# A change to a kernel

A Trainium2 kernel in raw Bass. Each change is traced through the code before it is run; then its result is given, and at the end why.

## The inputs

From the reference program:

~~~python
D_MODEL = 1024
BATCH = 1
SEQ = 256
DEPTH = 2
CHUNK = 64
N_MIXERS = 2
N_LAYERS_A = (DEPTH + N_MIXERS - 1) // N_MIXERS
N_LAYERS_B = DEPTH // N_MIXERS
CONV_A_WIDTH = 31
CONV_B_WIDTH = 3
N_GROUPS = 4
EXPERTS_PER_GROUP = 8
N_EXPERTS = N_GROUPS * EXPERTS_PER_GROUP
TOP_K = 2
D_EXPERT = D_MODEL // 2
ROUTE_BLOCK = 128
ALPHA = (2.0 * DEPTH) ** 0.25
BETA = (8.0 * DEPTH) ** -0.25
LN_EPS = 1e-5
HEAD_DIM = 64
ROPE_THETA = 10000.0
A_HEADS = 8
A_CONFIGS = ((128, 1), (512, 4), (2048, 16))
B_HEADS = 8
B_KV_HEADS = 2
B_WINDOW = 128
C_HEADS = 8
IDX_HEADS = 8
IDX_DIM = 64
TOPK_MAX = 256
QUERY_BLOCK = 128
BAND_BLOCK = 128
D_FF = 2816
DN_ALPHA = (2 * DEPTH) ** 0.25
DN_BETA = (8 * DEPTH) ** -0.25
A_W = A_HEADS * HEAD_DIM
B_QW = B_HEADS * HEAD_DIM
B_KW = B_KV_HEADS * HEAD_DIM
C_W = C_HEADS * HEAD_DIM
D_IN = sum(IN_SIZES)
_drawn_inputs = setup_inputs
def setup_inputs(seed=0):
    out = dict(first_inputs(seed))
    for name, value in second_inputs(seed + 1).items():
        if name != "x":
            out[name + "_2"] = value
    return out
def setup_inputs(seed=0):
    import zlib
    import numpy as np
    out = dict(_drawn_inputs(seed))
    spreads = {}
    factors = {'a_b_in': 6.142,
     'a_b_dw': 4.054,
     'a_ln_g': 15.743,
     'a_ln_b': 15.8,
     'a_b_out': 8.837,
     'r_b_group': 11.284,
     'r_b_expert': 7.376,
     'sink_b_2': 23.839,
     'mix_ln_b': 2.694,
     'ffn_ln_g': 2.783,
     'ffn_ln_b': 2.968}
    for name, (base, spread) in spreads.items():
        noise = np.random.default_rng([zlib.crc32(name.encode()), seed]).standard_normal(out[name].shape)
        drawn = base * np.exp(spread * noise) if base else spread * noise
        out[name] = __import__('jax').numpy.asarray(drawn.astype(out[name].dtype))
    for name, factor in factors.items():
        out[name] = (out[name] * factor).astype(out[name].dtype)
    return out
~~~

## The kernel

This version passes the check below. Parts that the changes do not touch are left out, as marked.

~~~python
from contextlib import ExitStack
import numpy as np
import concourse.bass as bass
from concourse import mybir
F32 = mybir.dt.float32
F32R = mybir.dt.float32r
U32 = mybir.dt.uint32
I32 = mybir.dt.int32
ALU = mybir.AluOpType
ACT = mybir.ActivationFunctionType
AX = mybir.AxisListType.X
P = 128
T = 256
D = 1024
KC = 8
E = 32
F = 512
DFF = 2816
DEPTH = 2
ALPHA = (2.0 * DEPTH) ** 0.25
EPS = 1e-5
NEG = -1e30
GONE = -3e38
# ... lines 24 to 30 stand in the diff
NCONST = 2113
CAP = 64
TWO_PI = 2.0 * np.pi
def split_const(value, parts, bits):
    out, rest = [], float(value)
    for _ in range(parts - 1):
        e = np.floor(np.log2(abs(rest))) + 1
        q = 2.0 ** (e - bits)
        c = np.floor(rest / q) * q
        out.append(float(c))
        rest -= c
    return out + [float(np.float32(rest))]
# ... lines 43 to 68 left out
class Queue:
    def __init__(self, sem):
        self.sem, self.n, self.ops, self.seen = sem, 0, [], {}
    def wait(self, *tokens):
        for tok in tokens:
            if tok is None:
                continue
            if isinstance(tok, list):
                self.wait(*tok)
                continue
            sem, v = tok
            if self.seen.get(id(sem), 0) < v:
                self.seen[id(sem)] = v
                self.ops.append(lambda e, sem=sem, v=v: e.wait_ge(sem, v))
    def do(self, fn, *waits, mark=True):
        self.wait(*waits)
        if not mark:
            self.ops.append(fn)
            return None
        self.n += 1
        self.ops.append(lambda e, fn=fn: fn(e).then_inc(self.sem, 1))
        return (self.sem, self.n)
    def dma(self, out, in_, sem, *waits):
        self.wait(*waits)
        self.ops.append(lambda e: e.dma_start(out, in_).then_inc(sem[0], 16))
# ... lines 94 to 98 left out
def program(nc, I, out):
    with ExitStack() as ctx:
# ... lines 101 to 105 left out
        order = []
        fences = []
        script(nc, I, out, keep, order, fences, True)
        queues = script(nc, I, out, keep, order, fences, False)
        blk = ctx.enter_context(nc.Block())
        for on, q in zip((blk.sync, blk.tensor, blk.vector, blk.scalar, blk.gpsimd), queues):
            on(lambda e, q=q: q.emit(e))
def script(nc, I, out, keep, order, keep_fences, learning):
    if True:
        sb = lambda name, shape, dt=F32: keep(name, lambda: nc.sbuf_tensor(name, shape, dt))
        sem = lambda name: keep("sem_" + name, lambda: nc.semaphore(name))
        dsem = lambda name: [sem(name), 0]
        PE, V, S, G, SP = (Queue(sem(n)) for n in ("pe", "ve", "ac", "po", "sy"))
        const = sb("const", [P, NCONST])
        ident = const[:, C_ID:C_ID + P]
        perm = const[:, C_PERM:C_PERM + P]
        ones = sb("ones", [P, P])
        ring = sb("ring", [P, NSLOT, SLOT])
        ring_sem = [dsem(f"r{i}") for i in range(NSLOT)]
        xa = sb("xa", [P, 2, D])
# ... lines 126 to 132 stand in the diff
        cols = sb("cols", [P, 5, P])
        mcol = sb("mcol", [P, 2, 48])
        ab = sb("ab", [P, 4, KC])
        gb = sb("gb", [P, D])
        lnp = sb("lnp", [P, 2, D])
        cos = sb("cos", [P, T])
        sin = sb("sin", [P, T])
        small = sb("small", [P, 512])
        arena = sb("arena", [P, AREA])
        YB = [keep(f"y{i}", lambda i=i: nc.psum_tensor(f"y{i}", [P, 512], F32)) for i in range(4)]
        WB = [keep(f"w{i}", lambda i=i: nc.psum_tensor(f"w{i}", [P, 512], F32)) for i in range(4)]
        y_read = [None] * 4
        w_read = [None] * 4
        w_next = [0]
        def bank():
            i = w_next[0] % 4
            w_next[0] += 1
            PE.wait(w_read[i])
            return i, WB[i]
        def area(off, *shape):
            n = int(np.prod(shape))
            assert off + n <= AREA, (off, shape)
            a = arena[:, off:off + n]
            if len(shape) == 1:
                return a
            names = "abcd"[:len(shape)]
            return a.rearrange(f"p ({' '.join(names)}) -> p {' '.join(names)}",
                               **{k: s for k, s in zip(names, shape)})
        released = []
        ln_plan = []
        def piece(*parts):
# ... lines 164 to 169 left out
            released.append(None)
            if n >= NSLOT:
                assert released[n - NSLOT] is not None, n
                SP.wait(released[n - NSLOT])
            for view, src in parts:
                tok = SP.dma(view(ring[:, s, :]), src, ring_sem[s])
            return n, ring[:, s, :], tok
        def block(src, k, n):
            view = lambda r: r[:, 0:k * n].rearrange("p (k n) -> p k n", k=k)
            i, r, tok = piece((view, src.rearrange("(k p) n -> p k n", p=P)))
            return i, view(r), tok
        unit_pe = [None] * UNITS
        unit_at = [0]
        low_by = [V]
        beside = ([], 5), ([], 12)
        unit_made = []
        unit_piece = {}
        fences = keep_fences
        def make_unit(i):
            key, src, k, n, cut, shape, last = order[i]
            if key not in unit_piece:
                unit_piece[key] = block(src, k, n)
            ni, w, tok = unit_piece[key]
            s = i % UNITS
            m = int(np.prod(shape))
            names = "abcd"[:len(shape)]
            vw = lambda j: wsp[:, s, j, 0:m].rearrange(f"p ({' '.join(names)}) -> p {' '.join(names)}",
                                                       **{c: z for c, z in zip(names, shape)})
            src_ = cut(w)
            th = S.do(lambda e: e.copy(vw(0), src_), tok, unit_pe[s])
            tl = low_by[0].do(lambda e: e.tensor_tensor(vw(1), src_, vw(0).bitcast(F32), ALU.subtract), th, unit_pe[s])
            for todo, rate in beside:
                for _ in range(rate):
                    if todo:
                        todo.pop(0)()
            if last:
# ... lines 206 to 223 stand in the diff
            return PE.do(lambda e: e.matmul(o, l, r, start=start, stop=stop, **kw), mark=mark)
        def tr(o, i, idn, mark=False):
            return PE.do(lambda e: e.transpose(o, i, idn), mark=mark)
        t_ones = G.do(lambda e: e.memset(ones[:, :], 1.0))
        nhalf = small[:, 0:1]
        t_nh = G.do(lambda e: e.memset(nhalf, -0.5))
        vrows = area(5000, 5, P)
# ... lines 231 to 234 left out
        def put(tile, at, name, ap, n):
            rows[name] = tile * P + at
            return (G if tile else SP).dma(vrows[at:at + n, tile, :], ap, s_v[tile])
# ... lines 238 to 255 left out
        bias = area(9472, 2, 3, 512)
        mrow = area(12544, 512)
        s_ab = dsem("s_ab")
        t_ab = [None]
# ... lines 260 to 279 left out
        posi = area(8192, T).bitcast(I32)
        s_p = dsem("s_p")
        t_p = G.dma(posi, I["positions_2"].to_broadcast([P, T]), s_p)
        PE.wait(t_const, t_ones, t0)
        wi, b = bank()
        tk = tr(b[:, 0:nv[0]], vrows[0:nv[0], 0, :], const[0:nv[0], 0:nv[0]], mark=True)
        t_col0 = V.do(lambda e, b=b: e.tensor_copy(cols[:, 0, 0:nv[0]], b[:, 0:nv[0]]), tk)
        w_read[wi] = t_col0
        def other_cols():
            wi, b = bank()
            PE.wait(t1, t2, t3, t4)
            for j in range(1, 5):
                tk = tr(b[:, (j - 1) * P:(j - 1) * P + nv[j]], vrows[0:nv[j], j, :], const[0:nv[j], 0:nv[j]], mark=(j == 4))
            for j in range(1, 5):
                tv = V.do(lambda e, j=j: e.tensor_copy(cols[:, j, 0:nv[j]], b[:, (j - 1) * P:(j - 1) * P + nv[j]]), tk)
            w_read[wi] = tv
        flat = cols[:, :, :].rearrange("p a b -> p (a b)")
        col = lambda name, i: flat[:, rows[name] + i:rows[name] + i + 1]
        colr = lambda name, i, n: flat[:, rows[name] + i:rows[name] + i + n]
# ... lines 299 to 305 stand in the diff
        t_x = S.dma(xa[:, :, :], x_ap, s_x)
        for l in range(2):
            for g in range(4):
                src = I["ada_b"][l:l + 1, :].rearrange("o (c g n) -> o g c n", c=3, g=4)[:, g, :, :]
                t_ab[0] = S.dma(bias[32 * g:32 * g + 32, l, :, :], src.to_broadcast([32, 3, 512]), s_ab)
        mod_done = {}
        jobs = []
        def ada(l, cb):
            b = YB[0]
            for kc in range(KC):
                n, w, tok = piece((lambda r: r, I["ada_w"][l, kc * P:(kc + 1) * P, cb * 2048:(cb + 1) * 2048]))
                PE.wait(tok, t_ca[0])
                if kc == 0:
                    PE.wait(y_read[0])
                for g in range(4):
                    tk = mm(b[32 * g:32 * g + 32, :], cact[:, kc, :], w[:, g * 512:(g + 1) * 512],
                            kc == 0, kc == KC - 1, mark=(g == 3))
                released[n] = tk
                if kc < KC - 1:
# ... lines 325 to 337 left out
            src = b[:, :].rearrange("p (j g r) -> p j g r", j=4, g=4)[:, :, :, 0]
            dst = mcol[:, l, cb * 16:(cb + 1) * 16].rearrange("p (g j) -> p j g", g=4)
# ... lines 340 to 349 left out
        def ada_inputs():
            for g in range(4):
                src = I["ada_b"][1:2, :].rearrange("o (c g n) -> o g c n", c=3, g=4)[:, g, :, :]
                t_ab[0] = S.dma(bias[32 * g:32 * g + 32, 1, :, :], src.to_broadcast([32, 3, 512]), s_ab,
                                *[(q.sem, q.n) for q in (PE, V, S, G)])
            t_ca[0] = V.do(lambda e: e.tensor_copy(cact, ca.unsqueeze(2).to_broadcast([P, KC, 32])),
                           *[(q.sem, q.n) for q in (PE, V, S, G)])
        def spread(l, which, *waits):
            PE.wait(mod_done[("row", l, which)])
            for h in range(2):
                wi, b = bank()
                p = 64 * which + 32 * h
                tk = mm(b[:, :], ones[p:p + 1, :], grow[p:p + 1, l, :], True, True, mark=True)
                tv = V.do(lambda e, b=b, h=h: e.tensor_scalar(gb[:, h * 512:(h + 1) * 512], b[:, :], 1.0, None, ALU.add), tk)
                w_read[wi] = tv
# ... lines 365 to 367 left out
        def fold(gcol, bcol, l, sc, sh, *waits):
            if sc is None:
                V.do(lambda e: e.tensor_copy(ab[:, 0, :], gcol), *waits)
                return V.do(lambda e: e.tensor_copy(ab[:, 1, :], bcol))
            t = V.do(lambda e: e.tensor_scalar(ab[:, 2, :], mvec(l, sc), 1.0, None, ALU.add), *waits)
            if gcol is None:
                V.do(lambda e: e.tensor_copy(ab[:, 0, :], ab[:, 2, :]), t)
                return V.do(lambda e: e.tensor_copy(ab[:, 1, :], mvec(l, sh)))
# ... lines 376 to 412 stand in the diff
        rs = small[:, 76:78]
        s_ln = dsem("s_ln")
        s_o = dsem("s_o")
        lnp_free = [None]
        t_ln = [None]
        xa_tok = [t_x]
        def load_ln(gsrc, bsrc, last=False):
            def load():
                SP.dma(lnp[:, 0, :], gsrc.to_broadcast([P, D]), s_ln, lnp_free[0])
                t_ln[0] = SP.dma(lnp[:, 1, :], bsrc.to_broadcast([P, D]), s_ln)
# ... lines 423 to 453 stand in the diff
                    tg = G.do(lambda e, t=t: e.tensor_tensor(xa[:, t, :], xa[:, t, :], lnp[:, 1, :], ALU.add), tg)
                lnp_free[0] = tg
                xa_tok[0] = tg
            return tx, rest
# ... lines 458 to 492 stand in the diff
        t_rope, t_sink = [], []
        def rotary_tables():
            ang = area(7424, T)
            kq = area(7680, T)
            red = area(7936, T)
            V.do(lambda e: e.tensor_copy(ang, posi), t_p)
            tk = V.do(lambda e: e.tensor_scalar(red, ang, const[:, C_INV:C_INV + 1], None, ALU.mult), (V.sem, V.n), t_const)
            magic = 1.5 * 2.0 ** 23
            tk = V.do(lambda e: e.tensor_scalar(kq, red, float(np.float32(1 / TWO_PI)), magic, ALU.mult, ALU.add), tk)
# ... lines 502 to 504 left out
            tk = V.do(lambda e: e.tensor_scalar(red, red, float(np.float32(3.1415925)), float(np.float32(-3.1415925)), ALU.min, ALU.max), tk)
            ta = S.do(lambda e: e.activation(sin[:, :], red, ACT.Sin), tk)
            ta = S.do(lambda e: e.activation(cos[:, :], red, ACT.Sin, scale=0.5), tk)
            tk = V.do(lambda e: e.tensor_tensor(cos[:, :], cos[:, :], cos[:, :], ALU.mult), ta)
            t_rope.append(V.do(lambda e: e.tensor_scalar(cos[:, :], cos[:, :], -2.0, 1.0, ALU.mult, ALU.add), tk))
            tk = V.do(lambda e: e.tensor_copy(sink[:, :, :, 0], sinkr[:, :].rearrange("p (l h) -> p l h", l=2)), t_m)
            t_sink.append(V.do(lambda e: e.tensor_copy(sink[:, :, :, 1], sinkr[:, :].rearrange("p (l h) -> p l h", l=2)), t_m))
        def mixer_a(t_h):
# ... lines 513 to 523 left out
            def tap(Q, j, f):
                if Q is G:
                    if j == 0:
                        t_acc[f] = S.do(lambda e: e.activation(acc[:, f, :], uT[:, f, 0:T], ACT.Identity,
                                                               bias=col("a_b_dw", f), scale=dw(0, f)), tu[f], tz)
# ... lines 529 to 542 left out
            for f in range(KC):
# ... lines 544 to 548 left out
                ts = S.do(lambda e, b=b, f=f, r=r: e.activation(tmp[:, r, :], b[:, T:2 * T], ACT.Sigmoid,
                                                                bias=col("a_b_in", 8 + f)), tk, tmp_rd[r])
# ... lines 551 to 565 left out
            t_free = tk
# ... lines 567 to 581 left out
            for t in range(2):
                for f in range(KC):
                    tk = mm(b[:, t:t + 1], sq[:, f, t * P:(t + 1) * P], ones[:, 0:1], f == 0, f == KC - 1,
                            mark=(f == KC - 1))
# ... lines 586 to 588 left out
            tg = G.do(lambda e: e.tensor_tensor(rsd, var, nhalf.to_broadcast([P, 2]), ALU.pow), tv, t_nh)
            wi, b = bank()
            PE.wait(tg)
            for t in range(2):
                ts = mm(b[:, t * P:(t + 1) * P], rsd[:, t:t + 1].to_broadcast([P, P]), ident, True, True, mark=(t == 1))
            tg = V.do(lambda e, b=b: e.tensor_copy(tmp[:, 1, :], b[:, 0:T]), ts)
            w_read[wi] = tg
            tzs = []
            for f in range(KC):
                tv = V.do(lambda e, f=f: e.tensor_tensor(acc[:, f, :], acc[:, f, :], tmp[:, 1, :], ALU.mult), tg)
                ts = S.do(lambda e, f=f: e.activation(sq[:, f, :], acc[:, f, :], ACT.Silu, bias=col("a_ln_b", f),
                                                      scale=col("a_ln_g", f)), tv, tk)
                tzs.append(split(hh[:, f, :], hl[:, f, :], sq[:, f, :], ts, t_free))
            for t in range(2):
                for h in range(2):
                    PE.wait(y_read[2 * t + h], t_m)
                    mm(YB[2 * t + h][:, :], ones[0:1, :], bout[:, h * 512:(h + 1) * 512], True, False)
            return out_rows("a_out", I["a_w_out"][0], tzs, started=True)
        def mixer_b(t_h):
# ... lines 608 to 614 left out
            src = I["b_w_in"][0]
            for f in range(KC):
# ... lines 617 to 634 left out
                tzf.append(V.do(lambda e, f=f: e.tensor_tensor(zT[:, f, :], zT[:, f, :], gbT[:, f, :], ALU.mult), tv, ta))
                ada_steps(1)
            ada_steps(8)
            tzs = [split(hh[:, f, :], hl[:, f, :], zT[:, f, :], tzf[f], tk) for f in range(KC)]
            return out_rows("b_out", I["b_w_out"][0], tzs)
        def moe(l, t_h):
            lg = area(0, 2, 40)
            m8 = area(80, 2, 2, 8)
            ix = area(112, 2, 2, 8).bitcast(U32)
            sc = area(144, 2, 8)
            ef = area(160, 2, 32)
            oh = area(224, 2, 2, 32)
            pen = area(352, 2, 32)
            cum = area(416, 2, 32)
            rk = area(480, 4)
            slot = area(484, 4)
            sg = area(488, 4, 4)
            jk = area(504, 4, 32)
            oo = area(632, 2, 32)
# ... lines 654 to 662 stand in the diff
            wrl = wsp[:, 2, 1, 0:288].rearrange("p (k n) -> p k n", k=KC)
            unit_all = [x for x in unit_pe]
            th = V.do(lambda e: e.tensor_copy(wrh, wr[:, l, :, :]), t_m, *unit_all)
            twr = V.do(lambda e: e.tensor_tensor(wrl, wr[:, l, :, :], wrh.bitcast(F32), ALU.subtract), th)
            wi, b = bank()
            PE.wait(t_m, t_ones, twr, *t_h)
            for t in range(2):
                o = b[:, 64 * t:64 * t + 36]
                for kc in range(KC):
                    for i, (a, z) in enumerate(((hh, wrh), (hl, wrh), (hh, wrl))):
                        mm(o, a[:, kc, t * P:(t + 1) * P], z[:, kc, :], kc == 0 and i == 0, False)
                tk = mm(o, ones[0:1, :], rb[:, l, :], False, True, mark=True)
# ... lines 675 to 678 left out
            w_read[wi] = tv
# ... lines 680 to 756 left out
            def gather(g, kc):
# ... lines 758 to 767 left out
                else:
                    tv = S.do(lambda e, b=b: e.activation(xg[:, u, kc, :], b[:, :], ACT.Identity, bias=ab[:, 1, kc:kc + 1],
                                                          scale=ab[:, 0, kc:kc + 1]), tk, x_done.get(g - 2))
# ... lines 771 to 775 left out
            def up(e_):
# ... lines 777 to 779 left out
                for h in range(4):
                    vw = lambda r, q: r.rearrange("p (k u n) -> p k u n", k=2, u=2)[:, :, q, :]
                    n, r, tok = piece(*[(lambda r, q=q: vw(r, q),
                                         I[nm][l, e_, 256 * h:256 * h + 256, :].rearrange("(k p) n -> p k n", p=P))
                                        for q, nm in enumerate(("e_w_gate", "e_w_up"))])
                    PE.wait(tok)
                    r4 = r.rearrange("p (k u n) -> p k u n", k=2, u=2)
                    for k in range(2):
                        kc = 2 * h + k
# ... lines 789 to 818 left out
            def down(e_):
                i = e_ % 2
                wi, b = bank()
                PE.wait(he_t[e_])
                for h in range(2):
                    n, w, tok = block(I["e_w_down"][l, e_, 256 * h:256 * h + 256, :], 2, D)
                    PE.wait(tok)
                    for c in range(2):
                        for dh in range(2):
                            tk = mm(b[64 * dh:64 * dh + 64, :], he[:, i, c, h, :], w[:, c, 512 * dh:512 * dh + 512],
                                    h == 0 and c == 0, h == 1 and c == 1, mark=(c == 1 and dh == 1))
                    released[n] = tk
                he_rd[i] = tk
                pr = (e_ // 2) % 2
                p0 = 64 * i
                for dh in range(2):
                    Q, nm = (S, "copy") if e_ % 2 else (V, "tensor_copy")
                    o = ye[p0:p0 + 64, pr, dh, :]
                    src = b[64 * dh:64 * dh + 64, :]
                    if e_ % 2:
                        tv = S.do(lambda e, o=o, src=src: e.copy(o, src), tk, ye_rd[pr])
                    else:
                        tv = V.do(lambda e, o=o, src=src: e.tensor_copy(o, src), tk, ye_rd[pr])
                w_read[wi] = tv
                ye_t[e_] = tv
            def combine(p):
                i = p % 2
                PE.wait(ye_t[2 * p], ye_t[2 * p + 1], ct_t[p])
                for t in range(2):
                    for dh in range(2):
                        if p == 0:
                            PE.wait(y_read[2 * t + dh])
                        tk = mm(YB[2 * t + dh][:, :], ct[:, i, t * P:(t + 1) * P], ye[:, i, dh, :], p == 0, p == E // 2 - 1,
                                mark=(dh == 1))
                    if t == 0:
                        tk0 = tk
                ye_rd[i] = ct_rd[i] = tk
                return [tk0, tk]
            choose(0)
# ... lines 858 to 864 stand in the diff
                if 1 <= e_ <= E:
                    down(e_ - 1)
                if e_ % 2 == 1 and e_ >= 3:
                    tk = combine((e_ - 3) // 2)
                if e_ < E:
                    turn(e_)
                    g = e_ // 8 + 1
# ... lines 872 to 875 left out
            late(l, t_blk, Sg, Cg, xg, hd, he, ye, ct, sc)
            for i in range(UNITS):
                unit_pe[i] = tk[1]
            fences.append(len(order)) if learning else None
            return tk
        def late(l, t_blk, Sg, Cg, xg, hd, he, ye, ct, sc):
            before = [(q.sem, q.n) for q in (PE, V, S, G)]
            pe, ve, ac = (Queue(x) for x in late_sems[:3])
# ... lines 884 to 890 left out
            def loads(e):
                x = at[id(e)]
                n = 0
                for h in range(4):
                    dst = ring[:, h, :].rearrange("p (k u n) -> p k u n", k=2, u=2)
                    for q, nm in enumerate(("e_w_gate", "e_w_up")):
                        src = I[nm][l].rearrange("e (h k p) n -> p h e k n", h=4, p=P)[:, h, bass.ds(x, 1), :, :]
                        e.dma_start(dst[:, :, q, :], src[:, 0, :, :]).then_inc(late_dma, 16)
                for h in range(2):
                    dst = ring[:, 4 + h, :].rearrange("p (k n) -> p k n", k=2)
                    src = I["e_w_down"][l].rearrange("e (h k p) n -> p h e k n", h=2, p=P)[:, h, bass.ds(x, 1), :, :]
                    e.dma_start(dst, src[:, 0, :, :]).then_inc(late_dma, 16)
# ... lines 903 to 907 left out
            for t in range(2):
                ve.do(lambda e, t=t: e.tensor_scalar(C1[:, t, :], io, sl(t, 0), sc[:, t, 5:6], ALU.is_equal, ALU.mult))
                tv = ve.do(lambda e, t=t: e.tensor_scalar(tmp1, io, sl(t, 1), sc[:, t, 6:7], ALU.is_equal, ALU.mult),
                           (ve.sem, ve.n))
# ... lines 912 to 955 left out
            def walk(q, who, body):
                def run(e):
                    e.wait_ge(*t_blk)
                    any_ = e.value_load(blk_n[0:1, 0:1], min_val=0, max_val=1)
                    with e.If(any_ != 0):
                        for tok in before:
                            e.wait_ge(*tok)
                        with e.Fori(0, 3) as r:
                            with e.Fori(0, E) as x:
# ... lines 965 to 970 left out
                                with e.If(here != 0):
                                    at[id(e)] = x
                                    body(e)
                                    if who is None:
                                        e.wait_ge(late_in, 4)
                                        for s_ in late_sems[:3] + [late_dma, late_in]:
                                            e.sem_clear(s_)
                                        for s_ in late_go:
                                            e.sem_inc(s_, 1)
                                    else:
                                        e.drain().then_inc(late_in, 1)
                                        e.wait_ge(late_go[who], 1)
                                        e.sem_clear(late_go[who])
                q.ops.append(run)
            walk(SP, None, loads)
            walk(PE, 0, pe.emit)
            walk(V, 1, ve.emit)
            walk(S, 2, ac.emit)
# ... lines 989 to 1003 stand in the diff
                proj(b[:, 0:T], cunit(name, win, 256 * j, q), t_h)
                tk = proj(b[:, T:2 * T], cunit(name, win, DFF + 256 * j, q), t_h)
                r = k % 4
                ts = S.do(lambda e, b=b, r=r: e.activation(hid[:, r, :], b[:, 0:T], ACT.Silu), tk, hrd[r])
                tv = V.do(lambda e, b=b, r=r: e.tensor_tensor(hid[:, r, :], b[:, T:2 * T], hid[:, r, :], ALU.mult), ts)
# ... lines 1009 to 1017 stand in the diff
            def take(*shape):
                nonlocal o
                a = area(o, *shape)
                o += int(np.prod(shape))
                return a
            qA, qB = take(4, T), take(4, T)
            kA, kB = take(4, T), take(2, T)
# ... lines 1025 to 1033 left out
            mT = vv[:, :, :].rearrange("p a (b t) -> p (a b) t", t=T)
            oh = zsp[:, :, 0, :]
# ... lines 1036 to 1038 left out
            def rope(src, dst, scale, tk, wi, *waits):
# ... lines 1040 to 1046 left out
                tg = G.do(lambda e, r=r: e.tensor_tensor(rot[:, r, :], raw[:, r, :], cos[:, :], ALU.mult), ta, t_rope, rot_rd[r])
                raw_rd[r] = [tg, tp]
                tv = V.do(lambda e, b=b: e.tensor_tensor(dst, b[:, 0:T], sin[:, :], ALU.mult), tp, t_rope, *waits)
# ... lines 1050 to 1059 left out
            def later(key, b, dst, scale, tk, wi, *waits):
                flush()
                pend.append((key, lambda: tok_of.__setitem__(key, rope(b[:, 0:T], dst, scale, tk, wi, *waits))))
            def feat_chunk(c0, f, dst, key, scale, *waits):
# ... lines 1064 to 1066 left out
                later(key, b, dst[:, f, :], scale, tk, wi, *waits)
            def dup(piece_, c0, dst, key, last, *waits):
# ... lines 1069 to 1071 left out
                later(key, b, dst, 1.0, tk, wi, *waits)
            def tokmajor(piece_, c0, n, dst, last, *waits):
                u = unit(*piece_, lambda w: w[:, :, c0:c0 + n], (KC, n), last)
                wi, b = bank()
                for t in range(2):
                    for kc in range(KC):
                        PE.wait(t_h[kc])
# ... lines 1079 to 1083 left out
                tv = V.do(lambda e, b=b: e.tensor_copy(dst, b[:, :].rearrange("p (t n) -> p t n", t=2)[:, :, 0:n]), tk, *waits)
# ... lines 1085 to 1088 left out
            def gate(bi, f):
# ... lines 1090 to 1143 left out
            last = [tv, tv]
# ... lines 1145 to 1157 left out
            def heads(qq, kk, mask, t_mask, vsl, t_v, t_qk, fill, sinks=None):
# ... lines 1159 to 1163 left out
                def scores(j):
# ... lines 1165 to 1167 left out
                    tkk, banks = [], []
                    for q in range(2):
                        p = 64 * q
                        wi, b = bank()
                        PE.wait(*[tok_of[key] for key in t_qk])
# ... lines 1173 to 1194 left out
                    if sinks is not None:
# ... lines 1196 to 1198 left out
                        ts = V.do(lambda e: e.tensor_tensor(dn, dn, t4, ALU.add), te, ts)
# ... lines 1200 to 1202 left out
                    for q in range(2):
                        for t, (a, z) in enumerate(SEG):
                            tg = G.do(lambda e, a=a, z=z, r=2 * u + q, i=2 * q + t: e.tensor_scalar(
# ... lines 1206 to 1221 left out
                def finish(j):
# ... lines 1223 to 1230 left out
                    th = V.do(lambda e, j=j: e.tensor_copy(oh[:, j, :], bo[:, 0:256]), tk, o_rd[j])
                    tl = V.do(lambda e, j=j: e.tensor_tensor(ol[:, j, :], bo[:, 0:256], oh[:, j, :].bitcast(F32), ALU.subtract), th)
# ... lines 1233 to 1298 left out
            t_ob = heads(qB, lambda j: kB[:, j // 2, :], const[:, C_MB:C_MB + 384], t_const,
                         lambda h, s_: vb[:, s_, 64 * (h // 4):64 * (h // 4) + 64], t_v["b"],
                         ("qb", "kb0", "kb1"), fill[:14], sk)
            t_oa = heads(qA, lambda j: kA[:, j, :], const[:, C_MA:C_MA + 384], t_const,
                         lambda h, s_: va[:, s_, 64 * h:64 * h + 64], t_v["a"],
# ... lines 1304 to 1306 left out
            t_free = (PE.sem, PE.n)
            tz = [split(hh[:, f, :], hl[:, f, :], mT[:, f, :], m_tok[f], t_free) for f in range(KC)]
            return out_rows(("w_out", l), I["w_out_2"][l], tz)
        jobs.append(ada(0, 0))
        ada_steps(8)
        other_cols()
        tf = fold(None, None, 0, SCM, SHM, mod_done[(0, 0)])
        t_h = to_feature(xa, [t_x, t_x], tf, None)
        xa_tok[0] = S.do(lambda e: e.activation(xa[:, :, :], xa[:, :, :], ACT.Copy, scale=ALPHA), (PE.sem, PE.n))
        for l in range(DEPTH):
# ... lines 1317 to 1323 stand in the diff
            tf = fold(colr("mix_ln_g", 8 * l, 8), colr("mix_ln_b", 8 * l, 8), l, SCF, SHF, *t_h)
            t_h = to_feature(vv, tx, tf, ty[1])
            ada_steps(8)
            rest()
# ... lines 1328 to 1334 stand in the diff
                jobs.extend([ada(1, 1), ada(1, 2)])
                ada_steps(5)
                tf = fold(g_, b_, 1, SCM, SHM, *t_h)
            else:
                tf = fold(g_, b_, None, None, None, *t_h)
            t_h = to_feature(vv, tx, tf, ty[1])
            ada_steps(3)
            rest()
        for l in range(DEPTH):
            for j in range(3):
                last = l == DEPTH - 1 and j == 2
                load_ln(I["ln_g_2"][l, j:j + 1, :], I["ln_b_2"][l, j:j + 1, :], last)
                if j == 0:
                    ty = ffn(("f1", l), I["ffn1_in_2"][l], I["ffn1_out_2"][l], t_h)
                elif j == 1:
# ... lines 1350 to 1356 stand in the diff
                    t_h = to_feature(vv, tx, tf, ty[1])
                rest()
        t_out = SP.dma(out[0].rearrange("(t p) d -> p t d", p=P), xa[:, :, :], s_o, xa_tok[0])
        SP.wait(t_out)
        return SP, PE, V, S, G
_INS = ["x", "c", "ada_w", "ada_b", "a_w_in", "a_b_in", "a_w_dw", "a_b_dw", "a_ln_g", "a_ln_b", "a_w_out", "a_b_out",
        "b_w_in", "b_w_dw", "b_w_out", "mix_ln_g", "mix_ln_b", "ffn_ln_g", "ffn_ln_b", "r_w_group", "r_b_group",
# ... lines 1364 to 1383 left out
~~~

## The check

Each version is built for the chip and then run in the instruction-level simulator with its race detector on. The run must end, and the outputs must be finite and agree with the reference within bounds. A version can fail by a data race, a semaphore race, a deadlock, NaN or inf, wrong values, a read of memory that it has not written, or a refusal by the build. The simulator fills memory that was never written with NaN and refuses most reads of bytes that still belong to an earlier tile.

## Change 1, to the kernel above

~~~diff
--- before.py
+++ after.py
@@ -24,7 +24,7 @@
 CW = 31
 SLOT = 2048
 NSLOT = 6
-AREA = 14080
+AREA = 13312
 UNITS = 3
 AHEAD = 2
 C_ID, C_PERM, C_MA, C_MB, C_MC, C_IO, C_IG, C_INV, C_TRI, C_I5 = 0, 128, 256, 640, 1024, 1408, 1440, 1472, 1473, 1601
@@ -126,7 +126,7 @@
         vv = sb("vv", [P, 2, D])
         hh = sb("hh", [P, KC, T], F32R)
         hl = sb("hl", [P, KC, T], F32R)
-        ht = sb("ht", [P, 2, 2, T])
+        ht = sb("ht", [P, 4, 2, T])
         wsp = sb("wsp", [P, UNITS, 2, 1024], F32R)
         zsp = sb("zsp", [P, 4, 2, T], F32R)
         grow = sb("grow", [P, 2, 512])
@@ -206,18 +206,27 @@
                 released[ni] = [th, tl]
             flat = lambda j: wsp[:, s, j, 0:m]
             unit_made.append((flat(0), flat(1), tl, s))
-        def unit(key, src, k, n, cut, shape, last):
+        def unit(key, src, k, n, cut, shape, last, ahead=AHEAD, hold=False):
             if learning:
                 order.append((key, src, k, n, cut, shape, last))
             i = unit_at[0]
             unit_at[0] += 1
             assert order[i][0] == key
             stop = min([f for f in fences if f > i] + [len(order)])
-            while len(unit_made) < min(i + 1 + AHEAD, stop):
+            while len(unit_made) < min(i + 1 + ahead, stop):
                 make_unit(len(unit_made))
             wh, wl, tok, s = unit_made[i]
+            if hold:
+                return wh, wl, s, tok
             PE.wait(tok)
             return wh, wl, s
+        def prime():
+            stop = min([f for f in fences if f > unit_at[0]] + [len(order)])
+            for low in (V, G):
+                if len(unit_made) < stop and not learning:
+                    low_by[0] = low
+                    make_unit(len(unit_made))
+            low_by[0] = V
         def done(s, tok):
             unit_pe[s] = tok
         def mm(o, l, r, start, stop, mark=False, **kw):
@@ -299,7 +308,7 @@
         def dw(j, f):
             r = j * 8 + f
             return cols[:, 3 + r // 124, r % 124:r % 124 + 1]
-        cact = area(13568, KC, 32)
+        cact = area(13056, KC, 32)
         ca = small[:, 8:16]
         ta = S.do(lambda e: e.activation(ca, colr("c", 0, 8), ACT.Silu), t_col0)
         t_ca = [V.do(lambda e: e.tensor_copy(cact, ca.unsqueeze(2).to_broadcast([P, KC, 32])), ta)]
@@ -376,37 +385,47 @@
             V.do(lambda e: e.tensor_tensor(ab[:, 0, :], ab[:, 2, :], gcol, ALU.mult), t)
             t = V.do(lambda e: e.tensor_tensor(ab[:, 3, :], ab[:, 2, :], bcol, ALU.mult))
             return V.do(lambda e: e.tensor_tensor(ab[:, 1, :], ab[:, 3, :], mvec(l, sh), ALU.add), t)
-        ht_rd = [None, None]
+        ht_rd = [None] * 4
         def to_feature(src, t_src, t_ab, t_free):
             toks = []
-            for f in range(0, KC, 2):
-                wi, b = bank()
-                for t in range(2):
-                    PE.wait(t_src[t])
-                    for q in range(2):
-                        tk = tr(b[:, q * T + t * P:q * T + (t + 1) * P], src[:, t, (f + q) * P:(f + q + 1) * P],
-                                ident, mark=(q == 1 and t == 1))
-                u = (f // 2) % 2
+            banks = [bank() for _ in range(4)]
+            ends = []
+            for t in range(2):
+                PE.wait(t_src[t])
+                for f in range(KC):
+                    tk = tr(banks[f // 2][1][:, f % 2 * T + t * P:f % 2 * T + (t + 1) * P], src[:, t, f * P:(f + 1) * P],
+                            ident, mark=(t == 1 and f % 2 == 1))
+                    if t == 1 and f % 2:
+                        ends.append(tk)
+            half, th, tl = [None] * 4, [None] * 4, [None] * 4
+            def affine(u):
+                (wi, b), tk = banks[u], ends[u]
                 for q in range(2):
                     o = ht[:, u, q, :]
                     i = b[:, q * T:(q + 1) * T]
-                    if u == 0:
-                        tv = V.do(lambda e, i=i, o=o, f=f + q: e.tensor_scalar(o, i, ab[:, 0, f:f + 1], ab[:, 1, f:f + 1],
-                                                                               ALU.mult, ALU.add), tk, t_ab, ht_rd[u])
+                    f = 2 * u + q
+                    if u % 2 == 0:
+                        half[u] = V.do(lambda e, i=i, o=o, f=f: e.tensor_scalar(o, i, ab[:, 0, f:f + 1], ab[:, 1, f:f + 1],
+                                                                                ALU.mult, ALU.add), tk, t_ab, ht_rd[u])
                     else:
-                        tv = S.do(lambda e, i=i, o=o, f=f + q: e.activation(o, i, ACT.Identity, bias=ab[:, 1, f:f + 1],
-                                                                            scale=ab[:, 0, f:f + 1]), tk, t_ab, ht_rd[u])
-                w_read[wi] = tv
-                hi, lo, fp = hh[:, f:f + 2, :], hl[:, f:f + 2, :], ht[:, u, :, :]
-                if u == 0:
-                    th = S.do(lambda e, hi=hi, fp=fp: e.copy(hi, fp), tv, t_free)
+                        half[u] = S.do(lambda e, i=i, o=o, f=f: e.activation(o, i, ACT.Identity, bias=ab[:, 1, f:f + 1],
+                                                                             scale=ab[:, 0, f:f + 1]), tk, t_ab, ht_rd[u])
+                w_read[wi] = half[u]
+            def high(u):
+                hi, fp = hh[:, 2 * u:2 * u + 2, :], ht[:, u, :, :]
+                if u % 2 == 0:
+                    th[u] = S.do(lambda e: e.copy(hi, fp), half[u], t_free)
                 else:
-                    th = V.do(lambda e, hi=hi, fp=fp: e.tensor_copy(hi, fp), tv, t_free)
-                Q = V if u else G
-                tl = Q.do(lambda e, hi=hi, lo=lo, fp=fp: e.tensor_tensor(lo, fp, hi.bitcast(F32), ALU.subtract), th, t_free)
-                ht_rd[u] = tl
-                toks += [[th, tl], [th, tl]]
-            return toks
+                    th[u] = V.do(lambda e: e.tensor_copy(hi, fp), half[u], t_free)
+            def low(u):
+                hi, lo, fp = hh[:, 2 * u:2 * u + 2, :], hl[:, 2 * u:2 * u + 2, :], ht[:, u, :, :]
+                Q = V if u % 2 else G
+                tl[u] = Q.do(lambda e: e.tensor_tensor(lo, fp, hi.bitcast(F32), ALU.subtract), th[u], t_free)
+                ht_rd[u] = tl[u]
+            for step, u in ((affine, 0), (affine, 1), (affine, 2), (high, 0), (low, 0), (high, 1), (low, 1), (affine, 3),
+                            (high, 2), (low, 2), (high, 3), (low, 3)):
+                step(u)
+            return [[th[f // 2], tl[f // 2]] for f in range(KC)]
         st = small[:, 32:56].rearrange("p (t h s) -> p t h s", t=2, h=2)
         mv = small[:, 64:68].rearrange("p (t s) -> p t s", t=2)
         ve = small[:, 72:74]
@@ -423,31 +442,39 @@
                 if not last:
                     t_ln[0] = S.do(lambda e: e.activation(lnp[:, :, :], lnp[:, :, :], ACT.Copy, scale=ALPHA), t_ln[0])
             ln_plan[:] = [len(released) + NSLOT + 3, load]
-        def layer_norm(t_y, gate):
-            tx = []
+        def layer_norm(t_y, gate, ahead):
+            tx = [None] * 2
             assert not ln_plan
-            for t in range(2):
-                for h in range(2):
-                    y = YB[2 * t + h]
-                    v = vv[:, t, h * 512:(h + 1) * 512]
-                    xs = xa[:, t, h * 512:(h + 1) * 512]
-                    if isinstance(gate, float):
-                        tk = V.do(lambda e, y=y, v=v, xs=xs: e.scalar_tensor_tensor(v, y[:, :], gate, xs, ALU.mult, ALU.add),
-                                  t_y[t], xa_tok[0])
-                        y_read[2 * t + h] = tk
-                    else:
-                        g = gb[:, h * 512:(h + 1) * 512]
-                        tk = V.do(lambda e, y=y, v=v, g=g: e.tensor_tensor(v, y[:, :], g, ALU.mult), t_y[t], gate)
-                        y_read[2 * t + h] = tk
-                        tk = V.do(lambda e, v=v, xs=xs: e.tensor_tensor(v, v, xs, ALU.add), tk, xa_tok[0])
-                    tk = V.do(lambda e, t=t, h=h, v=v: e.bn_stats(st[:, t, h, :], v), tk)
-                tk = V.do(lambda e, t=t: e.bn_aggr(mv[:, t, :], st[:, t, :, :].rearrange("p a b -> p (a b)")), tk)
-                tg = G.do(lambda e, t=t: e.tensor_scalar(ve[:, t:t + 1], mv[:, t, 1:2], EPS, None, ALU.add), tk)
-                tg = G.do(lambda e, t=t: e.tensor_tensor(rs[:, t:t + 1], ve[:, t:t + 1], nhalf, ALU.pow), tg, t_nh)
-                tx.append((tg, tk))
-            for t in range(2):
-                tx[t] = V.do(lambda e, t=t: e.tensor_scalar(vv[:, t, :], vv[:, t, :], mv[:, t, 0:1], rs[:, t:t + 1],
-                                                            ALU.subtract, ALU.mult), *tx[t])
+            def half(t, h):
+                y = YB[2 * t + h]
+                v = vv[:, t, h * 512:(h + 1) * 512]
+                xs = xa[:, t, h * 512:(h + 1) * 512]
+                if isinstance(gate, float):
+                    tk = V.do(lambda e: e.scalar_tensor_tensor(v, y[:, :], gate, xs, ALU.mult, ALU.add),
+                              t_y[t], xa_tok[0])
+                    y_read[2 * t + h] = tk
+                else:
+                    g = gb[:, h * 512:(h + 1) * 512]
+                    tk = V.do(lambda e: e.tensor_tensor(v, y[:, :], g, ALU.mult), t_y[t], gate)
+                    y_read[2 * t + h] = tk
+                    tk = V.do(lambda e: e.tensor_tensor(v, v, xs, ALU.add), tk, xa_tok[0])
+                return V.do(lambda e: e.bn_stats(st[:, t, h, :], v), tk)
+            def stats(t, tk):
+                tk = V.do(lambda e: e.bn_aggr(mv[:, t, :], st[:, t, :, :].rearrange("p a b -> p (a b)")), tk)
+                tg = G.do(lambda e: e.tensor_scalar(ve[:, t:t + 1], mv[:, t, 1:2], EPS, None, ALU.add), tk)
+                tg = G.do(lambda e: e.tensor_tensor(rs[:, t:t + 1], ve[:, t:t + 1], nhalf, ALU.pow), tg, t_nh)
+                tx[t] = (tg, tk)
+            def scale(t):
+                tx[t] = V.do(lambda e: e.tensor_scalar(vv[:, t, :], vv[:, t, :], mv[:, t, 0:1], rs[:, t:t + 1],
+                                                       ALU.subtract, ALU.mult), *tx[t])
+            half(0, 0)
+            stats(0, half(0, 1))
+            scale(0)
+            half(1, 0)
+            stats(1, half(1, 1))
+            if ahead:
+                prime()
+            scale(1)
             def rest():
                 for t in range(2):
                     tg = G.do(lambda e, t=t: e.tensor_tensor(xa[:, t, :], vv[:, t, :], lnp[:, 0, :], ALU.mult), tx[t], t_ln[0])
@@ -458,35 +485,44 @@
         def proj(dst, u, t_h):
             wh, wl, s_ = u
             for kc in range(KC):
-                PE.wait(t_h[kc])
-                for i, (a, z) in enumerate(((wh, hh), (wh, hl), (wl, hh))):
-                    tk = mm(dst, a[:, kc * P:(kc + 1) * P], z[:, kc, :], kc == 0 and i == 0, kc == KC - 1 and i == 2,
-                            mark=(kc == KC - 1 and i == 2))
+                PE.wait(t_h[kc][0])
+                for i, a in enumerate((wh, wl)):
+                    mm(dst, a[:, kc * P:(kc + 1) * P], hh[:, kc, :], kc == 0 and i == 0, False)
+            for kc in range(KC):
+                PE.wait(t_h[kc][1])
+                tk = mm(dst, wh[:, kc * P:(kc + 1) * P], hl[:, kc, :], False, kc == KC - 1, mark=(kc == KC - 1))
             done(s_, tk)
             return tk
         def cunit(name, src, c0, q, n=256):
             return unit((name, c0), src[:, c0:c0 + n], KC, n, lambda w: w[:, :, q * P:(q + 1) * P], (KC, P),
                         q == n // P - 1)
-        def rows_unit(k, n, u, zh, zl, t_z, started=False):
-            wh, wl, s_ = u
-            PE.wait(t_z)
+        def y_rows(n, items, started=False):
             out_ = []
             for t in range(2):
-                for h in range(2):
-                    if k == 0 and not started:
-                        PE.wait(y_read[2 * t + h])
-                    for i, (a, z) in enumerate(((wh, zh), (wl, zh), (wh, zl))):
-                        tk = mm(YB[2 * t + h][:, :], z[:, t * P:(t + 1) * P], a[:, h * 512:(h + 1) * 512],
-                                k == 0 and i == 0 and not started, k == n - 1 and i == 2, mark=(h == 1 and i == 2))
+                for k, (wh, wl, s_, *held), zh, zl, t_z in items:
+                    PE.wait(t_z, *held)
+                    for h in range(2):
+                        if k == 0 and not started:
+                            PE.wait(y_read[2 * t + h])
+                        for i, (a, z) in enumerate(((wh, zh), (wl, zh), (wh, zl))):
+                            tk = mm(YB[2 * t + h][:, :], z[:, t * P:(t + 1) * P], a[:, h * 512:(h + 1) * 512],
+                                    k == 0 and i == 0 and not started, k == n - 1 and i == 2, mark=(h == 1 and i == 2))
+                    if t:
+                        done(s_, tk)
                 out_.append(tk)
-            done(s_, tk)
             return out_
+        def row_unit(name, src, k, ahead=AHEAD):
+            j, q = divmod(k, 2)
+            return unit((name, j), src[256 * j:256 * j + 256, :], 2, D, lambda w: w[:, q, :], (D,), q == 1, ahead,
+                        ahead != AHEAD)
+        def last_rows(name, src, n, z, started=False):
+            items = [(k, row_unit(name, src, k, n - 1 - k)) + tuple(z(k)) for k in range(n - 3, n)]
+            return y_rows(n, items, started)
         def out_rows(name, src, t_z, started=False):
-            for k in range(KC):
-                j, q = divmod(k, 2)
-                u = unit((name, j), src[256 * j:256 * j + 256, :], 2, D, lambda w, q=q: w[:, q, :], (D,), q == 1)
-                ty = rows_unit(k, KC, u, hh[:, k, :], hl[:, k, :], t_z[k], started)
-            return ty
+            z = lambda k: (hh[:, k, :], hl[:, k, :], t_z[k])
+            for k in range(KC - 3):
+                y_rows(KC, [(k, row_unit(name, src, k)) + z(k)], started)
+            return last_rows(name, src, KC, z, started)
         def split(hi, lo, src, *waits):
             th = S.do(lambda e: e.copy(hi, src), *waits)
             return [th, G.do(lambda e: e.tensor_tensor(lo, src, hi.bitcast(F32), ALU.subtract), th)]
@@ -654,9 +690,9 @@
             xg = area(768, 2, KC, 512)
             Sg = wsp[:, 0:2, 0, :].rearrange("p u (t n) -> p u t n", t=2)
             Cg = area(8960, 2, 2, 512)
-            hd = area(11008, 2, T)
-            he = area(11520, 2, 2, 2, CAP)
-            ye = area(12032, 2, 2, 512)
+            hd = ht[:, 2, :, :]
+            he = ht[:, 3, :, :].rearrange("p a (b c s) -> p a b c s", b=2, c=2)
+            ye = area(11008, 2, 2, 512)
             ct = ht[:, 1, :, :]
             tmpc = ht[:, 0, :, :].rearrange("p a b -> p (a b)")
             wrh = wsp[:, 2, 0, 0:288].rearrange("p (k n) -> p k n", k=KC)
@@ -858,7 +894,7 @@
             for kc in range(KC):
                 gather(0, kc)
             choose(1)
-            ht_rd[0] = ht_rd[1] = None
+            ht_rd[:] = [None] * 4
             for e_ in range(E + 3):
                 if e_ < E:
                     up(e_)
@@ -989,15 +1025,12 @@
             walk(G, 3, lambda e: None)
         def ffn(name, win, wout, t_h):
             hid = area(0, 4, T)
+            oname = (name, "out")
             hrd, zrd = [None] * 4, [None] * 4
             th = {}
-            def down(k):
-                j, q = divmod(k, 2)
+            def z(k):
                 r = k % 4
-                u = unit((name, "o", j), wout[256 * j:256 * j + 256, :], 2, D, lambda w, q=q: w[:, q, :], (D,), q == 1)
-                ty = rows_unit(k, 22, u, zsp[:, r, 0, :], zsp[:, r, 1, :], th[k])
-                zrd[r] = ty[1]
-                return ty
+                return zsp[:, r, 0, :], zsp[:, r, 1, :], th[k]
             for k in range(22):
                 j, q = divmod(k, 2)
                 wi, b = bank()
@@ -1009,9 +1042,9 @@
                 w_read[wi] = tv
                 th[k] = split(zsp[:, r, 0, :], zsp[:, r, 1, :], hid[:, r, :], tv, zrd[r])
                 hrd[r] = th[k][1]
-                if k:
-                    down(k - 1)
-            return down(21)
+                if 0 < k < 20:
+                    zrd[(k - 1) % 4] = y_rows(22, [(k - 1, row_unit(oname, wout, k - 1)) + z(k - 1)])[1]
+            return last_rows(oname, wout, 22, z)
         def hybrid(l, t_h):
             W = I["w_in_2"][l]
             o = 0
@@ -1317,7 +1350,7 @@
             load_ln(I["mix_ln_g"][l:l + 1, :], I["mix_ln_b"][l:l + 1, :])
             ty = mixer_a(t_h) if l == 0 else mixer_b(t_h)
             tg = spread(l, 0)
-            tx, rest = layer_norm(ty, tg)
+            tx, rest = layer_norm(ty, tg, False)
             if l == 0:
                 jobs.append(ada(1, 0))
                 ada_steps(5)
@@ -1328,7 +1361,7 @@
             tg = spread(l, 1)
             load_ln(I["ffn_ln_g"][l:l + 1, :], I["ffn_ln_b"][l:l + 1, :])
             ty = moe(l, t_h)
-            tx, rest = layer_norm(ty, tg)
+            tx, rest = layer_norm(ty, tg, l == 1)
             g_, b_ = colr("ffn_ln_g", 8 * l, 8), colr("ffn_ln_b", 8 * l, 8)
             if l == 0:
                 ada_inputs()
@@ -1350,7 +1383,7 @@
                     ty = hybrid(l, t_h)
                 else:
                     ty = ffn(("f2", l), I["ffn2_in_2"][l], I["ffn2_out_2"][l], t_h)
-                tx, rest = layer_norm(ty, 1.0 if j == 1 else 0.5)
+                tx, rest = layer_norm(ty, 1.0 if j == 1 else 0.5, not last)
                 if not last:
                     i = 8 * (3 * l + j)
                     tf = fold(colr("ln_g_2", i, 8), colr("ln_b_2", i, 8), None, None, None, *t_h)
~~~

### Trace

1. The hunks in order:
   - `AREA` goes from 14080 to 13312.
   - `ht` goes from 2 slots to 4.
   - `unit` gains `ahead` and `hold`, and `prime` is new.
   - `cact` moves from 13568 to 13056.
   - `to_feature` takes four W banks at once and runs t outermost.
   - `layer_norm` is reordered and may call `prime`.
   - `proj` runs all `hh` products before the `hl` products.
   - `rows_unit` becomes `y_rows`, `row_unit` and `last_rows`.
   - In `moe`, `hd` and `he` move to `ht[2]` and `ht[3]`, `ye` moves to 11008, and four `ht_rd` entries are reset.
   - `ffn` keeps rows 19 to 21 for `last_rows`.
   - The callers pass an `ahead` flag.

2. Arena. `bias` covers 9472 to 12544, `mrow` 12544 to 13056, and `cact` 13056+8*32 = 13312, exactly `AREA`. In `moe`, `Cg` ends at 8960+2048 = 11008, and `ye` runs from 11008 to 13056. No printed region overlaps `cact`. The areas of `mixer_a` and the rest of `hybrid`'s `take` calls are left out, so their ends cannot be formed.

3. SBUF. `ht` grows by 2*2*256*4 = 4096 bytes and the arena shrinks by 768*4 = 3072, so the net is +1024.
   - Printed tensors: 8452+512+49152+8192 (`xa`) = 66308. `vv`, `hh`, `hl` and `ht` make it 99076. `wsp` 24576, `zsp` 8192 and `grow` 4096 make it 135940. `cols` 2560, `mcol` 384, `ab` 128, `gb` 4096 and `lnp` 8192 make it 151300. `cos`, `sin`, `small` and the arena 53248 make it 208644.
   - The Trainium skill (SBUF) gives about 208 KiB usable. That leaves about 4,200 bytes for the unprinted tensors. `wr` as [P,2,8,36] would take 2304 and the row bias 288, which fits. The full total cannot be formed from the printed lines.

4. `to_feature` banks. Four successive `bank()` calls give four different W banks, each preceded by `PE.wait(w_read[i])`. For t=0, f=0..7 write the first half of each T block; for t=1 the second. The marks at t=1, f=1,3,5,7 make `ends[0..3]`. Can V read bank 0 while PE still writes it? `affine(0)` waits for `ends[0]`, the last transpose into that bank; PE then writes other banks only. V reads banks u=0,2 and S u=1,3, so no bank has two engines. `w_read[wi] = half[u]` is the second q on the same engine, which covers the first.

5. `ht` and `hh` ordering. `affine(u)` waits `ht_rd[u]`, which is the earlier `tl[u]`; that waited on `th[u]`, so both readers are past. `high(u)` waits `half[u]` and `t_free`; `low(u)` waits `th[u]`. V's list is affine 0, affine 2, high 1, low 1, high 3, low 3; S's is affine 1, high 0, affine 3, high 2. S `high(0)` needs V `affine(0)`, V `high(1)` needs S `affine(1)`, and V `high(3)` needs S `affine(3)`, which follows S `high(0)`. No cycle forms.

6. `hd` and `he` in `ht`. Might expert 0 overwrite `ht[2]` while G's `low(2)` still reads it? The router has `PE.wait(t_m, t_ones, twr, *t_h)` and `t_h` holds every [th, tl]; writers of `hd` follow PE products after that. At the far end `ht_rd[:] = [None] * 4` drops the guard. The next `affine` waits a transpose, which follows `down` with `PE.wait(he_t[e_])` on PE, and the Trainium skill (TensorE) states that matmuls complete in program order. The `late` pass also ends in a drain of each engine and a go signal. Shapes agree: [P,2,256] splits into 2,2,64, matching `he`.

7. `proj`. The first product has start at kc=0, i=0. Fifteen more run without it, then eight `hl` products, the last with stop and mark. The second projection into the same bank begins after the first group is finished, so clearing the bank's bits costs nothing. All entries of `t_h` are two-element lists, as `return [[th[f // 2], tl[f // 2]] ...]` makes them.

8. Unit slots in `ffn`. By the end of k=21's second `cunit`, index i, units i+1 and i+2, which are rows 19 and 20, are made. `last_rows` asks for row 19 with ahead 2 and so makes row 21 as i+3, in slot i%3. Its `unit_pe` is the token that `proj` just stored through `done`. Rows 20 and 21 then use ahead 1 and 0, so nothing overwrites the three held slots. The held tokens are waited through `PE.wait(t_z, *held)`; row 19 has ahead equal to `AHEAD` and is waited in `unit`. With KC=8 the rows are 5,6,7: unit 5 makes 7 in the slot of 4, already done.

9. Row products. For t=0 the three items run over YB 0,1, then for t=1 over YB 2,3. Start is only at k=0, stop at n-1. `ty[0]` is marked after the third item, so V may read YB 0,1 while PE writes other banks. `zrd` for r=0 before k=20 comes from row 16 at k=17, and for r=1 from row 17 at k=18; both are set. Row 19 sits in r=3, unused again.

10. Ring. The piece of rows 18 and 19 stays held while k=20's two cunit pieces load; row 19 then releases it, before row 20's piece. With six slots no `released[n - NSLOT]` is None. The key `((name,"out"), j)` differs from `(name, c0)`. `load_ln` needs nine more pieces from a count that already includes the primed ones; an `ffn` has 33, so `assert not ln_plan` holds.

11. `layer_norm` and `prime`. `scale(0)` waits G's power and V's aggregate. `bn_aggr` waits the later `bn_stats`, whose count covers the earlier. `prime` puts V's low part before `scale(1)`: it waits S's copy, which waits a DMA and `unit_pe`, none depending on `scale(1)`. G's low part stands after both powers. After `moe`, l=1, `unit_pe` is `tk[1]` and the fence f equals `unit_at[0]`, so `f > unit_at[0]` skips it. The mixers pass False, so `moe`'s use of `wsp` is not invaded. The learning pass makes no primed unit, and `order` stays equal.

12. Legality. G subtracting into F32R SBUF is what `split` does too, and no G operand is in PSUM. Nothing printed calls the removed `rows_unit`.

13. The riskiest new access is `hd`/`he` sharing `ht` with the guard cleared; `PE.wait(*t_h)` at entry and the PE order at exit close it. What stays open is only in unprinted places: SBUF total and arena ends. The forecast is that it passes.

Verdict before the run: it passes the check (chance of passing: 79 in 100).

### Result

The version failed with a data race.

~~~text
RaceCondition: Single-core race (core 0)
WRITE(ring) without proper synchronization with prior op READ(ring) which is DVE instruction #996, but this WRITE is only synchronized with DVE instructions through #995. The current op is SDMA packets on HWDGE queue of SP (qSPDynamicHW) engines 0,1,2,3,4,5,6,7,8,9,10,11,12,13,14,15 (#772 on engine 0).
Prior Instruction I-19395 : DVE TensorTensor wait:S[ac]>=524 out=[dt.float32r@wsp_set+5120:[[6144, 128], [1, 1024]]] in=[dt.float32@ring_set+2048:[[12288, 128], [256, 8], [1, 128]], dt.float32@wsp_set+4096:[[6144, 128], [1, 1024]]] op=AluOpType.subtract  update:S[ve]++1
Current Instruction I-1564 :  SP DMACopy wait:S[po]>=169 out=[dt.float32@ring_set+2048:[[12288, 128], [256, 8], [1, 256]]] in=[dt.float32@in_w_in_2_dram_set+5576:[[6600, 128], [844800, 8], [1, 256]]] queue=qSPDynamicHW mode=Copy oob_is_err=True cce_op=AluOpType.bypass single_packet=False ant_dge_precooked=True  update:S[r1]+=16
~~~

## Trying a fix

The DMA refills ring slot 1 (offset 2048) while DVE #996, a unit's low part, still counts as reading it. That op reads columns 0 to 127 of a 256-wide block, its first cut, into `wsp` slot 2. `prime` sets `low_by[0] = low` for V, then G. The first two hybrid units are likely cuts of one piece, so V reads cut 0 and G the last. `released[ni] = [th, tl]` keeps only the last cut's tokens: hence the wait on S[po]>=169. G's chain through `stats(1)` explains #995, the `bn_aggr` just before `prime`. One engine's order formerly covered earlier cuts; the `prime` loop broke that. The release must carry every cut's readers. Collecting them in `make_unit` serves every unit and keeps the V/G split.

~~~diff
--- before.py
+++ after.py
@@ -185,4 +185,5 @@
         unit_made = []
         unit_piece = {}
+        unit_read = {}
         fences = keep_fences
         def make_unit(i):
@@ -203,6 +204,8 @@
                     if todo:
                         todo.pop(0)()
+            reads = unit_read.setdefault(ni, [])
+            reads[:0] = [th, tl]
             if last:
-                released[ni] = [th, tl]
+                released[ni] = reads
             flat = lambda j: wsp[:, s, j, 0:m]
             unit_made.append((flat(0), flat(1), tl, s))
~~~

The refill now waits for both V's and G's reads. Newest tokens stand first, so `Queue.wait` skips older counts of one semaphore and adds a wait only where engines differ. V's read needs S's copy and a DMA already queued ahead on SP, so no cycle forms. No memory is added. The remaining risk is a later fault that this one hid, in the hybrid's left-out lines or the final values; a pass is likelier. Chance of passing: 81 in 100.

The patched version passed the check.

The pass bears out that the release lacked a reader; the patched version was not run on a chip. It cures the fault: SP's release now carries each cut's readers, and the V/G split stays. It gives up only refilling such a slot before V's read ends. That the hybrid's first units are two cuts of one piece is a guess at left-out lines, marked likely.

## Why change 1 failed

The Trainium skill's overview states the deciding rule: engines run independently, ordered only by semaphores, and unsynchronised access to the same memory is a real hazard. Before the change, `low_by = [V]` in the printed lines gave a piece's subtractions one counter on a FIFO queue, so the last count implied the earlier ones. A chip could overwrite weights still being read (not run).

The trace in hindsight. Step 10 stopped short. It checked when a piece is released and that no `released[n - NSLOT]` is None, never which readers the release covers.

Step 11 noted that `prime` puts one low part on V and the next on G, but did not test that against the release of the piece. Setting `low_by[0] = low` beside the release line and the two-unit cut `q == n // P - 1` would have shown the gap.

In `ffn` the two primed units belong to different pieces, and the second piece's release list also lacked its G read. There another chain orders it: `proj` waits for `t_h[kc][1]`, which includes G's later `low(0)`, and that piece's last unit waits for the `proj` token through `unit_pe[s]`. The hybrid's first two units, likely cuts of one piece, had no such chain.

Step 13 therefore erred in placing all that was open in unprinted lines.

To carry over. When a change moves some of a buffer's readers to another engine, recheck every release that keeps only the last reader's token: that token is enough only while the earlier readers share its engine, or other waits or an explicit drain order them before the refill.
